# A change to a kernel

A Trainium2 kernel in raw Bass. Each change is traced through the code before it is run; then its result is given, and at the end why.

## The inputs

From the reference program:

~~~python
D_MODEL = 1024
BATCH = 1
SEQ = 256
DEPTH = 2
POOL_WINDOWS = (2, 4, 8, 16)
POOL_GROUPS = len(POOL_WINDOWS)
POOL_GROUP_DIM = D_MODEL // POOL_GROUPS
POOL_WIDTH = POOL_GROUPS * POOL_GROUP_DIM
ATTN_GROUPS = ((128, 1), (512, 4), (2048, 16))
HEADS_PER_GROUP = 4
N_HEADS = HEADS_PER_GROUP * len(ATTN_GROUPS)
HEAD_DIM = D_MODEL // 8
ATTN_WIDTH = N_HEADS * HEAD_DIM
ATTN_OUT = HEADS_PER_GROUP * HEAD_DIM
Q_BLOCK = 64
NEG_INF = -1e30
N_BUCKETS = 32
MAX_DISTANCE = 1024
D_FF = ((8 * D_MODEL // 3 + 255) // 256) * 256
CONV_WIDTH = 3
EPS = 1e-6
SPLITS = [int(s) for s in np.cumsum([POOL_WIDTH, ATTN_WIDTH, ATTN_WIDTH, ATTN_WIDTH, D_MODEL])]
IN_WIDTH = POOL_WIDTH + 3 * ATTN_WIDTH + 2 * D_MODEL
DEPTH_2 = 1
GRID_W = 64
CTX_LEN = 256
HEAD_DIM_2 = D_MODEL // 16
A_HEADS = 4
B_HEADS = 4
C_HEADS = 8
A_WIDTH = A_HEADS * HEAD_DIM_2
B_WIDTH = B_HEADS * HEAD_DIM_2
C_WIDTH = C_HEADS * HEAD_DIM_2
MIX_WIDTH = A_WIDTH + B_WIDTH + C_WIDTH
HGRN_CHUNK = 16
def setup_inputs(seed=0):
    out = dict(first_inputs(seed))
    for name, value in second_inputs(seed + 1).items():
        if name != "x":
            out[name + "_2"] = value
    return out
def setup_inputs(seed=0):
    import zlib
    import numpy as np
    out = dict(_drawn_inputs(seed))
    spreads = {}
    factors = {'pool_scale': 3.872,
     'norm1': 3.139,
     'conv_b': 17.528,
     'rel_bias': 2.947,
     'norm1_gain_2': 7.641,
     'norm2_gain_2': 36.6,
     'b_ada_2': 2.704,
     'hgrn_gn_gain_2': 64.0,
     'rwkv_w_up_2': 32.208,
     'rwkv_a0_2': 8.0,
     'rwkv_kk_scale_2': 64.0,
     'rwkv_k_a_2': 8.0,
     'rwkv_ln_gain_2': 64.0,
     'rwkv_ln_bias_2': 64.0,
     'na_q_gain_2': 64.0,
     'na_k_gain_2': 64.0,
     'na_rpb_2': 64.0,
     'b_router_group_2': 51.848,
     'b_router_expert_2': 64.0,
     'norm2': 5.626,
     'ctx_2': 3.043,
     'c_ctx_2': 4.304,
     'rwkv_w0_2': 8.0}
    for name, (base, spread) in spreads.items():
        noise = np.random.default_rng([zlib.crc32(name.encode()), seed]).standard_normal(out[name].shape)
        drawn = base * np.exp(spread * noise) if base else spread * noise
        out[name] = jnp.asarray(drawn.astype(out[name].dtype))
    for name, factor in factors.items():
        out[name] = (out[name] * factor).astype(out[name].dtype)
    return out
~~~

## The kernel

This version passes the check below. Parts that the changes do not touch are left out, as marked.

~~~python
from contextlib import ExitStack
import numpy as np
import concourse.bass as bass
from concourse import mybir
F32 = mybir.dt.float32
U32 = mybir.dt.uint32
ALU = mybir.AluOpType
ACT = mybir.ActivationFunctionType
AX_X = mybir.AxisListType.X
P = 128
D = 1024
KT = D // P
S = 256
ST = S // P
DEPTH = 2
EPS = 1e-6
NEG = -1e30
SLOTS, SLOTS_X = 4, 12
BLOCK = 4096
DMA_SCRATCH = 1024
R_SIZE = 36360
# ... lines 22 to 24 left out
N_HEADS = HEADS_PER_GROUP * NG
# ... lines 26 to 28 left out
FT = FF // P
# ... lines 30 to 37 left out
    jobs = [("x1", j, "dve") for j in range(4)]
# ... lines 39 to 60 left out
for _name, _j, _e in JOBS:
# ... lines 62 to 83 left out
        for name, j, _ in LAYER_BLOCKS:
# ... lines 85 to 90 left out
NB1 = len(BLOCKS1)
ADA_SETS, ADA_BLOCKS, ADA_COLS = 3, 4, 2048
# ... lines 93 to 95 left out
SPLIT_DOWN = [("down", i) for i in range(FT // 2)]
# ... lines 97 to 99 left out
N_DOWN = len(SPLIT_DOWN)
HALF = 256
# ... lines 102 to 109 left out
    half = N_BUCKETS // 2
# ... lines 111 to 120 left out
        half = window // (2 * dilation)
# ... lines 122 to 135 left out
CTX = 256
T2 = S + CTX
H2 = 64
A_W = 256
# ... lines 140 to 145 left out
N_EXP, PER_GROUP, MG, D_EXP = 32, 8, 4, 512
QUAD = 4
SLOTS_E = P // QUAD
# ... lines 149 to 152 left out
LCH = S // CH
# ... lines 154 to 158 left out
for _name, _n in (("norm1_gain_2", 8), ("rwkv_mu_2", 9), ("rwkv_kk_scale_2", 2),
                  ("rwkv_k_a_2", 2), ("rwkv_r_k_2", 2), ("rwkv_w0_2", 4), ("rwkv_a0_2", 4), ("hgrn_lb_logits_2", 4),
                  ("na_q_gain_2", 1), ("na_k_gain_2", 1), ("mod", 32), ("norm2_gain_2", 8), ("mod_moe", 16)):
    VEC2[_name] = (_r, _n)
    _r += _n
# ... lines 164 to 188 stand in the diff
    return f, b
GROUP_STAGES = ("gates", "products", "MX1", "XMX1", "MX2", "XMX2", "MX3", "XMX3", "MX4", "XMX4", "MX5", "XMX5",
                "G", "H", "Psi")
# ... lines 192 to 196 left out
           ("MX4", 0): (3, 3), ("MX4", 1): (3, 4), ("XMX4", 0): (3, 5), ("XMX4", 1): (3, 6)}
# ... lines 198 to 204 stand in the diff
    for n in range(len(LEVELS)):
        steps += [("level", n), ("proj", beside[n])]
    steps += [("cross", 0), ("proj", ("cv", 3)), ("hsum", 0), ("proj", ("b", 0)), ("hout", 0)]
    steps += [("window", j) for j in range(4)] + [("proj", ("b", 1))] + [("window", j) for j in range(4, 8)]
# ... lines 209 to 214 stand in the diff
        if group_step in PREPARE:
            steps.append(("prepare", PREPARE[group_step]))
# ... lines 217 to 223 left out
def group_jobs(stage, g):
# ... lines 225 to 233 left out
    if stage == "Psi":
        return [("PS", g, "act"), ("GT", g, "act")]
    n = int(stage[-1])
    if stage[0] == "M":
# ... lines 238 to 246 stand in the diff
        elif step == "carry":
# ... lines 248 to 286 left out
JOBS2 = second_plan()
JOB2 = {(name, j): n for n, (name, j, _) in enumerate(JOBS2)}
# ... lines 289 to 299 stand in the diff
    tail = False
    for job in order:
# ... lines 302 to 311 left out
def second_constants():
# ... lines 313 to 325 left out
    base = np.concatenate([blk, id64, rw], axis=1)
# ... lines 327 to 364 left out
        self.eng, self.sem, self.base, self.n = eng, sem, 0, 0
# ... lines 366 to 370 left out
def build(nc, d, out):
    ctx = ExitStack()
    with ctx:
        def sb(name, shape, dt=F32):
            return ctx.enter_context(nc.sbuf_tensor(name, shape, dt))
        def sem(name):
            return ctx.enter_context(nc.semaphore(name))
        def rounded_views(*pieces):
            with ExitStack() as over:
                return [over.enter_context(nc.sbuf_tensor(name, shape, F32R if name[:3] != "gap" else F32))
                        for name, shape in pieces]
        F32R = mybir.dt.float32r
        [w_low] = rounded_views(("w_low", [P, SLOTS, BLOCK]))
        wring = sb("wring", [P, SLOTS, BLOCK])
# ... lines 385 to 391 left out
        x_at = q_at + 2 * N_HEADS * S + ST * AW + 2 * KT * S + 2 * NG * S
        assert x_at == fixed + 3 * FT * S
        _, x_low, w_high = rounded_views(("gap0", [P, x_at]), ("x_low", [P, KT, S]), ("w_high", [P, 2, KT, HALF]))
# ... lines 395 to 400 stand in the diff
            n = int(np.prod(shape))
            v = R[:, at[0]:at[0] + n]
            at[0] += n
            if len(shape) == 1:
                return v
            names = "abcd"[:len(shape)]
            return v.rearrange(f"p ({' '.join(names)}) -> p {' '.join(names)}", **dict(zip(names, shape)))
        bias = part(N_HEADS, 384)
# ... lines 409 to 432 left out
        at[0] = logit_at
# ... lines 434 to 447 left out
        loaded = [sem(f"block_loaded{i}") for i in range(SLOTS_X)]
# ... lines 449 to 520 left out
        def wait_emptied(eng, l, job):
            who, n = EMPTIED[job]
            if who == "act":
                eng.wait_ge(act_emptied, l * N_ACT + n)
# ... lines 525 to 540 stand in the diff
        rbias = part(40)
        gain2 = part(KT)
        mul_rt = part(KT)
# ... lines 544 to 547 left out
        st = part(80)
# ... lines 549 to 554 stand in the diff
        pB_w, pB_a, pB_g = part(T2), part(T2), part(S)
        rstage = R[0:C_HEADS, at[0] - 896:at[0]].rearrange("p (r c) -> p r c", c=P)
        x_area = at[0]
# ... lines 558 to 560 left out
        cq, ck, cv = part(4, S), part(4, T2), part(4, 512)
# ... lines 562 to 565 left out
        halves = attn_c[:, 2 * P + 2 * S + 64:2 * P + 2 * S + 78]
# ... lines 567 to 576 stand in the diff
        nbias = nhank
# ... lines 578 to 583 stand in the diff
        nL = xs[:, 1, :].rearrange("p (b t) -> p b t", b=2)
        ho = xs_flat[:, 0:ST * A_W].rearrange("p (t n) -> p t n", t=ST)
# ... lines 586 to 625 left out
        at[0] = r_area
        NN = part(4, 2, LCH, 64)
        GT = part(4, LCH, 64)
# ... lines 629 to 634 left out
        at[0] = R_SIZE - BLOCK
# ... lines 636 to 647 left out
        at[0] = x_area
        yb, ysq, nSA, bo, gg = part(8, 64), part(8, 64), part(4, LCH, 64), part(8), part(8, 64)
        assert at[0] <= r_area
        at[0] = route_area
# ... lines 652 to 654 left out
        sel1, sel2, m2, order = part(ST, PER_GROUP), part(ST, PER_GROUP), part(ST), part(PER_GROUP)
# ... lines 656 to 665 left out
        at[0] = turn_area
        xg = part(KT, P)
        yg = xg[:, :, :].rearrange("p k s -> p (k s)")
# ... lines 669 to 679 left out
        vec_in, early_in, base_in, late_in, mod_in = sem("vec_in"), sem("early_in"), sem("base_in"), sem("late_in"), sem("mod_in")
        rpb_in, rpb_out, nhank_in, moe_c_in, stored = sem("rpb_in"), sem("rpb_out"), sem("nhank_in"), sem("moe_c_in"), sem("stored")
        full2, moe_full, moe_used = sem("full2"), sem("moe_full"), sem("moe_used")
        act_emptied2 = sem("act_emptied2")
        sumsq2, rms2, shift_mid = sem("sumsq2"), sem("rms2"), sem("shift_mid")
# ... lines 685 to 690 left out
        dve_emptied2 = sem("dve_emptied2")
# ... lines 692 to 705 left out
        def wait_full2(eng, job):
            eng.wait_ge(full2, JOB2[job] + 1)
# ... lines 708 to 715 stand in the diff
            i = expert_slot(m)
            return wring[:, i, :] if i < SLOTS else ring_more[i - SLOTS]
# ... lines 718 to 724 stand in the diff
        def turn(sw_, pair, odd, n, of):
# ... lines 726 to 728 left out
        def mod_col(c, part_of, k):
            m = VEC2["mod"][0] + 16 * c + 8 * part_of + k
            return cols2[:, m:m + 1]
        def shift_parts(j):
            if j == 0:
                return [(pB_r[:, 0, :], 0, S, 0), (pB_r[:, 1, :], S, S, 1)]
# ... lines 735 to 740 stand in the diff
            def source(l, name, j):
# ... lines 742 to 755 left out
            def wait_free(n):
                l, name, j = BLOCKS1[n]
                if name == "ada":
                    sp.wait_ge(ada_used, j + 1)
                elif name == "down" and j < 5:
                    sp.wait_ge(down_used, l * (N_DOWN - 1) + 2 * (j + 1))
                else:
                    wait_full(sp, l, LAST_USE[(name, j)] or ("down", 3))
# ... lines 764 to 767 left out
            def mod_at(part_of, c, ap):
                at_ = (part_of // 2) * P * 512 + (part_of % 2) * 2 * SLOTS_E * 512 + c * 512
                return bass.AP(tensor=mod_dram.tensor, offset=at_, ap=ap)
# ... lines 771 to 778 left out
            def early_load(j):
# ... lines 780 to 826 left out
                elif j == 10:
                    sp.wait_ge(mod_out, 16 * ADA_SETS)
                    for i in range(2):
                        row = VEC2["mod_moe"][0] + 8 * i
# ... lines 831 to 840 stand in the diff
                sp.dma_start(h[:, t, :], d["x"][0, t * P:(t + 1) * P, :]).then_inc(h_in[t], 16)
            gain_row(0, "norm1")
            for n, (l, name, j) in enumerate(BLOCKS1):
                if n >= SLOTS:
                    wait_free(n - SLOTS)
# ... lines 846 to 854 left out
                dst = wring[:, n % SLOTS, 0:size].rearrange("p (k n) -> p k n", k=k)
                if n == 0:
                    sp.dma_start(dst[:, 0:4, :], src[:, 0:4, :]).then_inc(first_in, 16)
                    dst, src = dst[:, 4:8, :], src[:, 4:8, :]
# ... lines 859 to 887 left out
                if (l, name, j) == (1, "k", 1):
# ... lines 889 to 916 stand in the diff
# ... lines 917 to 940 left out
        def _(pe):
# ... lines 942 to 958 left out
            def modulate(l, i):
# ... lines 960 to 964 left out
                ww = w(l, "ada", i, 2, ADA_COLS)
# ... lines 966 to 971 left out
            for l in range(DEPTH):
# ... lines 973 to 989 left out
                def split_rows(name, j, xh, xl, tokens_out=False, low_ready=None, x_parts=None):
# ... lines 991 to 998 left out
                    for k in range(last + 1):
# ... lines 1000 to 1005 left out
                        for m, (ww, xx) in enumerate(((high, xh), (high, xl), (low, xh))):
                            for i in range(2):
                                part_of = slice(i * P, (i + 1) * P)
# ... lines 1009 to 1131 left out
                return bank2(name, j)
# ... lines 1133 to 1171 stand in the diff
                for kk_ in range(2):
                    for t in range(ST):
                        mm = pe.transpose(b[:, kk_ * S + t * P:kk_ * S + t * P + P], src(2 * j + kk_, t), ident[:, :])
                mm.then_inc(full2, 1)
            def heads64(b, chunks, lhs, rhs, start=True, stop=True, out=None, skip=False):
                for c in chunks:
                    for hd in range(2):
                        q = slice(64 * hd, 64 * hd + 64)
                        o = c if out is None else out(c)
                        mm = pe.matmul(b[q, 64 * o:64 * o + 64], lhs(q, c), rhs(q, c), start=start, stop=stop,
                                       skip_group_check=skip)
                return mm
            wait_emptied(pe, DEPTH - 1, ("down", 3))
            pe.wait_ge(ctx_ready, 2)
            for j in range(4):
                turn4("xc", j, lambda k, t: ctxb[:, t, k * P:(k + 1) * P])
# ... lines 1188 to 1195 stand in the diff
                for i, (q_of, k_of, pr, ts, tq) in enumerate(parts):
# ... lines 1197 to 1511 left out
            def expert_turn(sw_, pair, odd):
# ... lines 1513 to 1525 left out
                for m in range(2 * QUAD):
# ... lines 1527 to 1534 left out
                    ww = expert_block(m0 + m).rearrange("p (u k n) -> p u k n", u=QUAD, k=2)
# ... lines 1536 to 1546 left out
                for k in range(D_EXP // P):
                    m = m0 + 2 * QUAD + k
                    pe.wait_ge(loaded[expert_slot(m)], expert_loads(sw_, pair, m))
                    ww = expert_block(m).rearrange("p (u n) -> p u n", u=QUAD)
# ... lines 1551 to 1570 left out
        def _(act_eng):
            a = act_eng
            a.dma_start(ident[:, :], d["c_ident"]).then_inc(ident_in, 16)
            def high(l, n):
                job = SPLITS[n]
                wait_block(a, l, job[0], job[1] // 2)
                if job[0] == "down":
# ... lines 1578 to 1583 stand in the diff
                a.activation(stats[:, 12:14], stats[:, 10:12], ACT.Sqrt).then_inc(rms_ready, 1)
            def first_part(k):
                c = slice(4 * k, 4 * k + 4)
# ... lines 1587 to 1599 left out
            for l in range(DEPTH):
# ... lines 1601 to 1653 left out
                for g in range(4):
                    b = bank[JOB[("pool", g)] % 4]
                    wait_full(a, l, ("pool", g))
                    for kk in range(2):
                        k = 2 * g + kk
                        ins = a.activation(x_high[:, k, :], b[:, kk * S:(kk + 1) * S], ACT.Copy,
                                           scale=cols[:, V_PS + k:V_PS + k + 1])
# ... lines 1661 to 1689 left out
                for j in range(11):
# ... lines 1691 to 1693 left out
                    for kk in range(2):
                        f = 2 * j + kk
                        a.activation(act[:, f, :], b[:, kk * S:(kk + 1) * S], ACT.Identity,
                                     scale=cols[:, V_CW + FT + f:V_CW + FT + f + 1],
                                     bias=cols[:, V_CB + f:V_CB + f + 1]).then_inc(conv_mid, 1)
# ... lines 1699 to 1707 left out
                for j in range(11, FT):
# ... lines 1709 to 1712 left out
                    if l == DEPTH - 1 and j == 16:
                        a.wait_ge(early_in, 16 * N_EARLY_DMA)
                        for t in range(ST):
                            a.activation((gmix, gmoe)[t], ctxb[:, t, :], ACT.Square, accum_out=st[:, 4 + t:5 + t]).then_inc(sumsq2, 1)
                    if l == DEPTH - 1 and j == 18:
                        a.wait_ge(ms2, 1)
                        a.activation(st[:, 8:10], st[:, 6:8], ACT.Sqrt).then_inc(rms2, 1)
# ... lines 1720 to 1725 stand in the diff
                    a.wait_ge(down_used, l * (N_DOWN - 1) + N_DOWN - 1)
                    high(l + 1, 0)
            for j in range(4):
                t, c = j // 2, slice((j % 2) * 512, (j % 2 + 1) * 512)
                wait_emptied(a, DEPTH - 1, ("down", j))
                a.activation(junk2[:, 0:512], h[:, t, c], ACT.Square, accum_out=st[:, j:j + 1]).then_inc(sumsq2, 1)
                a.wait_ge(hn_ready, j + 1)
                a.activation(junk2[:, 512:1024], xs[:, t, c], ACT.Square, accum_out=st[:, 48 + j:49 + j]).then_inc(sumsq2, 1)
                a.wait_ge(sumsq2, 2 * j + 4)
            a.wait_ge(ms2, 2)
            a.activation(st[:, 20:24], st[:, 16:20], ACT.Sqrt).then_inc(rms2, 1)
# ... lines 1737 to 1758 stand in the diff
                elif name in ("ff", "fb"):
                    f, kx = (fF, kF) if name == "ff" else (fB, kB)
                    b = full_bank((name, j))
                    a.activation(kx[:, j, :], b, ACT.Sigmoid, scale=-1.0)
                    a.activation(f[:, j, :], b, ACT.Sigmoid).then_inc(act_emptied2, 1)
                elif name == "ai":
                    take((name, j), ai[:, 2 * j:2 * j + 2, :], split=2)
                elif name == "ag":
# ... lines 1767 to 1779 stand in the diff
                    L = nL[:, i % 2, :]
                    a.wait_ge(nneg_ready, i + 1)
                    a.activation(L, L, ACT.Exp, bias=st[:, o:o + 1], accum_out=st[:, o + 1:o + 2]).then_inc(nprob_ready, 1)
# ... lines 1783 to 1826 left out
            for step, g in MIXER_STEPS:
                if step == "proj":
                    if g == ("b", 0):
# ... lines 1830 to 1835 stand in the diff
                elif step == "cross":
                    for j in range(2):
                        take(("cross", j), ATx[:, j, :, :, :].rearrange("p d r s -> p (d r) s"), split=4)
                elif step == "hsum":
                    for t in range(2):
                        take(("ho", t), ho[:, t, :], n=A_W)
                        wait_emptied2(a, ("ho", t))
# ... lines 1843 to 1877 left out
            a.activation(ysq[:, :, :], yb[:, :, :], ACT.Square).then_inc(ysq_ready, 1)
# ... lines 1879 to 1881 left out
            a.dma_start(moe_c, d["c2_moe"][:, 0:2 * P + S // SLOTS_E]).then_inc(moe_c_in, 16)
            a.dma_start(slot_no, d["c2_moe"][:, 2 * P + S // SLOTS_E:]).then_inc(moe_c_in, 16)
            for j in range(4):
# ... lines 1885 to 1891 stand in the diff
# ... lines 1892 to 1894 left out
            for t in range(ST):
                a.activation(xs[:, t, :].rearrange("p (k q) -> p k q", k=KT), h[:, t, :].rearrange("p (q k) -> p k q", k=KT),
                             ACT.Copy, scale=st[:, 30 + t:31 + t]).then_inc(xs3_ready, 1)
# ... lines 1898 to 1902 left out
            def expert_turn(sw_, pair, odd):
                m0 = odd * TURN_BLOCKS
                a.wait_ge(moe_full, turn(sw_, pair, odd, 1, 8))
                for i in range(4):
                    ins = a.activation(xg[:, i, :], banks8[0][:, i * P:(i + 1) * P], ACT.Identity,
                                       scale=mulT[:, 2, i:i + 1], bias=mod2[:, 0, i:i + 1])
# ... lines 1909 to 1922 left out
        def _(v):
# ... lines 1924 to 1964 left out
            def low(l, n):
                job = SPLITS[n]
                wait_high(v, l, job)
                if job[0] == "down":
                    v.tensor_tensor(down_rows(l, job[1], w_low), down_rows(l, job[1], wring), down_high(l, job[1]).bitcast(F32),
                                    ALU.subtract).then_inc(w_low_ready, 1)
# ... lines 1971 to 1976 stand in the diff
# ... lines 1977 to 1979 left out
                v.tensor_tensor(half_block(0, ("u", 0), w_low)[:, c, :], half_block(0, ("u", 0), wring)[:, c, :],
                                high_of(0, ("u", 0)).bitcast(F32)[:, c, :], ALU.subtract).then_inc((first_low, w_low_ready)[k], 1)
# ... lines 1982 to 2013 left out
            for l in range(DEPTH):
# ... lines 2015 to 2150 left out
                for j in range(11, FT):
# ... lines 2152 to 2159 left out
                    if l == DEPTH - 1 and j == 17:
                        v.wait_ge(sumsq2, 2)
                        v.tensor_scalar(st[:, 6:8], st[:, 4:6], 1.0 / D, EPS, ALU.mult, ALU.add).then_inc(ms2, 1)
                    if l == DEPTH - 1 and j == 19:
                        v.wait_ge(rms2, 1)
                        chain(v.reciprocal(st[:, 10:12], st[:, 8:10]))
                        for t in range(ST):
# ... lines 2167 to 2172 stand in the diff
                if l < DEPTH - 1:
# ... lines 2174 to 2185 left out
            v.wait_ge(sumsq2, 10)
# ... lines 2187 to 2189 left out
            chain(v.tensor_scalar(st[:, 18:20], st[:, 54:56], 1.0 / D, None, ALU.mult))
            v.scalar_tensor_tensor(st[:, 18:20], st[:, 16:18], EPS, st[:, 18:20], ALU.mult, ALU.add).then_inc(ms2, 1)
# ... lines 2192 to 2210 stand in the diff
            v.wait_ge(early_in, 16 * N_EARLY_DMA)
            v.scalar_tensor_tensor(mulT[:, 2, :], mod2[:, 1, :], 1.0, gain2, ALU.add, ALU.mult).then_inc(mul_ready, 1)
# ... lines 2213 to 2311 left out
            def group_step(stage, g):
# ... lines 2313 to 2346 left out
                elif stage[0] == "X":
                    n = int(stage[-1])
                    if n < 5:
                        v.tensor_tensor(w.X[:, :, :], w.X[:, :, :], b3(("XU", 8 * g + n)), ALU.subtract)\
                            .then_inc(dve_emptied2, 1)
                    v.tensor_tensor(w.XT[:, :, :], w.XT[:, :, :], b3(("XTU", 8 * g + n)), ALU.subtract)\
                        .then_inc(dve_emptied2, 1)
                    wait_emptied2(v, ("XTU", 8 * g + n))
                    if n < 5:
                        v.memset(st[:, 63:64], 0.0).then_inc(mt_ready, 1)
# ... lines 2357 to 2363 stand in the diff
                    chain(v.memset(zeros, 0.0))
# ... lines 2365 to 2372 left out
                    v.tensor_tensor(Kd[:, 0, :, :], kF[:, :, S:T2], XS[:, :, :], ALU.mult).then_inc(kc_ready, 1)
                    v.tensor_tensor(Kd[:, 1, :, :], kB[:, :, S:T2], XP[:, :, :], ALU.mult).then_inc(kc_ready, 1)
                    v.tensor_tensor(Ksum[:, :, :], kF[:, :, 0:S], kB[:, :, 0:S], ALU.add).then_inc(ksum_ready, 1)
                    v.wait_ge(kc_ready, 2)
# ... lines 2377 to 2382 stand in the diff
                        b = full_bank(("hs", j))
                        v.tensor_tensor(hst[:, j, :, :], b[:, 0:A_W].rearrange("p (r m) -> p r m", r=2),
                                        ones_blk.unsqueeze(1).broadcast_to([P, 2, P]), ALU.mult).then_inc(dve_emptied2, 1)
# ... lines 2386 to 2526 left out
            for j in range(4):
# ... lines 2528 to 2533 stand in the diff
                if j % 2 == 1:
# ... lines 2535 to 2537 left out
            v.wait_ge(sumsq2, 14)
# ... lines 2539 to 2731 left out
~~~

## The check

Each version is built for the chip and then run in the instruction-level simulator with its race detector on. The run must end, and the outputs must be finite and agree with the reference within bounds. A version can fail by a data race, a semaphore race, a deadlock, NaN or inf, wrong values, a read of memory that it has not written, or a refusal by the build. The simulator fills memory that was never written with NaN and refuses most reads of bytes that still belong to an earlier tile.

## Change 1, to the kernel above

~~~diff
--- before.py
+++ after.py
@@ -164,25 +164,25 @@
 N_VEC2 = _r
 N_VEC2_DMA = 17
 BACK = (4, 7, 2, 3)
-BLOCKS2 = [("w_in_2", c, n) for c, n in ((0, 512), (512, 512), (1024, 256), (2432, 512), (2944, 512), (3456, 512),
-                                         (1280, 512), (1792, 512), (2304, 128))]
-N_BASE_DMA, N_EARLY_DMA, N_MOD_DMA = 13, 3, 4
+IN2 = [(0, 256), (1024, 256), (256, 256), (512, 256), (768, 256), (2432, 256), (2688, 256), (2944, 256), (3200, 256),
+       (3456, 256), (3712, 256), (1280, 256), (1536, 256), (1792, 256), (2048, 256), (2304, 128)]
+BLOCKS2 = [("w_out_2", 512 * j, 512) for j in range(2)]
+N_BASE_DMA, N_EARLY_DMA, N_MOD_DMA = 13, 3, 2
 EXPERT_ORDER = (4, 2, 3, 5, 6, 7, 8, 0, 9, 1, 10, 11)
-BLOCKS2 += [("w_out_2", 512 * j, 512) for j in range(2)]
-SLOT2 = [0, 1, 0, 1, 0, 1, 0, 1, 0] + [0, 1]
-TURN2 = [SLOT2[:n + 1].count(SLOT2[n]) for n in range(len(BLOCKS2))]
-B_WOUT = 9
-BEFORE2 = [("ff", 1), ("ai", 1), ("ag", 0), ("cq", 1), ("ck", 3), ("cv", 3), ("b", 2), ("GT", 3), ("GT", 3)]
-PROJ_C = {("aq", 0): (0, (0, P), S), ("ff", 0): (0, (2 * P,), 2 * S), ("ff", 1): (0, (3 * P,), 2 * S),
-          ("fb", 0): (1, (0,), 2 * S), ("fb", 1): (1, (P,), 2 * S),
-          ("cq", 0): (3, (0, P), S), ("cq", 1): (3, (2 * P, 3 * P), S),
-          ("b", 0): (6, (0, P), S), ("b", 1): (6, (2 * P,), 2 * S), ("b", 2): (6, (3 * P,), 2 * S),
-          ("b", 3): (7, (0,), 2 * S), ("b", 4): (7, (P,), 2 * S), ("b", 5): (7, (2 * P,), 2 * S),
-          ("b", 6): (7, (3 * P,), 2 * S), ("b", 7): (8, (0,), S)}
-PROJ_C.update({("ck", j): (4, (j * P,), 2 * S) for j in range(4)})
-PROJ_T = {("ai", j): (1, (2 * j, 2 * j + 1), 2 * P, 4 * P) for j in range(2)}
-PROJ_T.update({("ag", 0): (2, (0, 1), 0, 2 * P)})
-PROJ_T.update({("cv", j): (5, (j,), 0, 4 * P) for j in range(4)})
+AREAS2 = (48, 6832, 17664, 23744, 27840)
+IN_CHANNELS = {("aq", 0): (0, (0, P)), ("ff", 0): (2, (0,)), ("ff", 1): (2, (P,)), ("fb", 0): (3, (0,)), ("fb", 1): (3, (P,)),
+               ("cq", 0): (5, (0, P)), ("cq", 1): (6, (0, P)), ("ck", 0): (7, (0,)), ("ck", 1): (7, (P,)),
+               ("ck", 2): (8, (0,)), ("ck", 3): (8, (P,)), ("b", 0): (11, (0, P)), ("b", 1): (12, (0,)), ("b", 2): (12, (P,)),
+               ("b", 3): (13, (0,)), ("b", 4): (13, (P,)), ("b", 5): (14, (0,)), ("b", 6): (14, (P,)), ("b", 7): (15, (0,))}
+ONLY_S = (("aq", 0), ("cq", 0), ("cq", 1), ("b", 0), ("b", 7))
+IN_TOKENS = {("ag", 0): (1, (0, 1)), ("ai", 0): (4, (0, 1)), ("ai", 1): (4, (2, 3))}
+IN_TOKENS.update({("cv", j): (9 + j // 2, (2 * (j % 2), 2 * (j % 2) + 1)) for j in range(4)})
+LAST_JOB = {n: job for table in (IN_CHANNELS, IN_TOKENS) for job, (n, _) in table.items()}
+HOME2 = "EXGECGECGECEFEFE"
+TAKEN_FROM = {2: None, 3: ("aq", 0), 4: ("xc", 3), 5: ("ff", 1), 6: ("fb", 1), 7: ("ai", 1), 8: ("cq", 0), 9: ("cq", 1),
+              10: ("ck", 1), 11: ("cv", 1), 12: ("ho", 1), 13: ("b", 0), 14: ("b", 2), 15: ("b", 4)}
+SPLIT_BEHIND = {("aq", 0): 3, ("ag", 0): 4, ("ff", 1): 5, ("fb", 1): 6, ("ai", 1): 7, ("cq", 0): 8, ("ck", 0): 9, ("ck", 1): 10,
+                ("cv", 1): 11, ("b", 0): 13, ("b", 2): 14, ("b", 4): 15}
 def step_chunks(i):
     f = (4 + i) if i < 4 else i - 4
     b = (7 - i) if i < 4 else 7 - i
@@ -198,7 +198,7 @@
 def inverse_inputs(g, n):
     return 10 * (g // 2) + 2 * (n - 1) + g % 2 + 1
 def mixer_steps():
-    steps = [("proj", job) for job in (("aq", 0), ("ff", 0), ("ff", 1), ("fb", 0), ("fb", 1), ("ai", 0), ("ai", 1), ("ag", 0),
+    steps = [("proj", job) for job in (("aq", 0), ("ag", 0), ("ff", 0), ("ff", 1), ("fb", 0), ("fb", 1), ("ai", 0), ("ai", 1),
                                        ("cq", 0), ("cq", 1))]
     steps += [("carry", 0), ("diag", 0)]
     beside = [("ck", j) for j in range(4)] + [("cv", j) for j in range(3)]
@@ -209,6 +209,16 @@
     steps += [("qsum", 0), ("proj", ("b", 2)), ("ksq", 0), ("proj", ("b", 3)), ("qnorm", 0), ("early", 0), ("proj", ("b", 4)), ("rope", 0),
               ("knorm", 0), ("rope", 1), ("vtok", 0), ("proj", ("b", 5)), ("rope", 2), ("kunit", 0), ("proj", ("b", 6)),
               ("rope", 3), ("proj", ("b", 7)), ("kunit", 1), ("bstart", 0)]
+    with_splits = []
+    for step, g in steps:
+        with_splits.append((step, g))
+        if step == "proj" and g in SPLIT_BEHIND:
+            with_splits.append(("split", SPLIT_BEHIND[g]))
+            if g == ("fb", 1):
+                with_splits.append(("carry_in", 0))
+        if step == "hsum":
+            with_splits.append(("split", 12))
+    steps = with_splits
     i = 0
     for n, group_step in enumerate(GROUP_STEPS):
         steps.append(("group", group_step))
@@ -238,9 +248,8 @@
         return [("T1", 8 * g + n, "act")]
     return ([("XU", 8 * g + n, "dve")] if n < 5 else []) + [("XTU", 8 * g + n, "dve")]
 def second_plan():
-    both = ("act", "dve")
     jobs = [("vec", 0, "dve")]
-    jobs += [("xc", j, both[j % 2]) for j in range(4)] + [("xl", j, both[j % 2]) for j in range(4)]
+    jobs += [("xc", j, "dve") for j in range(4)] + [("xl", j, "dve") for j in range(4)]
     for step, g in MIXER_STEPS:
         if step == "proj":
             jobs.append(g + ("dve" if g[0] == "b" else "act",))
@@ -289,11 +298,12 @@
 assert len(JOB2) == len(JOBS2)
 EMPTIED2 = {}
 _count = {"act": 0, "dve": 0}
-for _name, _j, _e in JOBS2:
+EMPTIED_ORDER = JOBS2[0:1] + JOBS2[5:9] + JOBS2[1:5] + JOBS2[9:]
+for _name, _j, _e in EMPTIED_ORDER:
     _count[_e] += 1
     EMPTIED2[(_name, _j)] = (_e, _count[_e])
 def second_banks():
-    order = [job[:2] for job in JOBS2 if job[0] != "wout"]
+    order = [job[:2] for job in EMPTIED_ORDER if job[0] != "wout"]
     for j, after in enumerate((("st", 3), ("st", 4), ("gg", 0), ("gg", 0))):
         order.insert(order.index(after) + 1 + (j == 3), ("wout", j))
     bank, earlier, last, n = {}, {}, {}, 0
@@ -395,6 +405,15 @@
         _, a_low, a_high = rounded_views(("gap1", [P, fixed + FT * S]), ("a_low", [P, FT, S]), ("a_high", [P, FT, S]))
         _, at_high, at_low = rounded_views(("gap2", [P, q_at]), ("at_high", [P, HEADS_PER_GROUP, S]),
                                            ("at_low", [P, HEADS_PER_GROUP, S]))
+        of_e, of_c, of_f, of_hT, of_g = AREAS2
+        half = KT * HALF
+        _, in_f = rounded_views(("gap8", [P, of_f + 4 * T2 + 192]), ("in_f", [P, KT, HALF]))
+        _, in_e, _, in_c, _, in_x, _, hT_low, in_g, _, hT_high = rounded_views(
+            ("gap3", [P, of_e]), ("in_e", [P, KT, HALF]), ("gap4", [P, of_c - of_e - half]), ("in_c", [P, KT, HALF]),
+            ("gap5", [P, of_f + 4 * T2 - of_c - half]), ("in_x", [P, KT, HALF]),
+            ("gap6", [P, of_hT - of_f - 4 * T2 - half]), ("hT_low", [P, KT, T2]), ("in_g", [P, KT, HALF]),
+            ("gap7", [P, R_SIZE - BLOCK - of_g - half]), ("hT_high", [P, KT, T2]))
+        high_in = {"E": in_e, "C": in_c, "F": in_f, "X": in_x, "G": in_g}
         R = sb("R", [P, R_SIZE])
         at = [0]
         def part(*shape):
@@ -525,16 +544,18 @@
             else:
                 eng.wait_ge(dve_emptied, l * N_DVE + n)
         at[0] = 0
-        gmoe = part(D)
         mod2 = part(2, KT)
         mulT = part(3, KT)
+        at[0] += -at[0] % 16
+        e_area = at[0]
+        gmoe = part(D)
         turn_area = at[0]
+        gmix = part(D)
         base = part(P + 64 + 18 * 64)
         ones_blk, id64 = base[:, 0:P], base[:, P:P + 64]
         rw_mask = base[:, P + 64:P + 64 + 18 * 64].rearrange("p (m t) -> p m t", t=64)
         mixtok = part(ST, 768)
         cols2 = part(N_VEC2)
-        gmix = part(D)
         lng = part(2, 64)
         lnb = part(2, 64)
         hgain = part(A_W)
@@ -549,6 +570,7 @@
         lb = part(6, 4)
         mu2 = part(2, 9)
         kam = part(2)
+        at[0] += -at[0] % 16
         route_area = at[0]
         pB_r, pB_k, pB_v = part(2, S), part(2, T2), part(2, T2)
         ctxb = R[:, at[0] - 2 * S - 4 * T2:at[0] - 2 * S - 4 * T2 + ST * D].rearrange("p (t n) -> p t n", t=ST)
@@ -567,10 +589,13 @@
         spread_of = attn_c[0:8, 2 * P + 2 * S + 78:]
         a_area = at[0]
         aq = part(2, S)
-        fF, fB, kF, kB = part(2, T2), part(2, T2), part(2, T2), part(2, T2)
+        at[0] += -at[0] % 16
+        f_area = at[0]
+        fF, kF, fB, kB = part(2, T2), part(2, T2), part(2, T2), part(2, T2)
         ai, ag = part(4, A_W), part(2, A_W)
         hg_mask = part(len(LEVELS) * 2 * P // 4).bitcast(mybir.dt.uint8).rearrange("p (m t) -> p m t", t=P)
         junk2 = R[:, a_area:a_area + D]
+        at[0] += -at[0] % 16
         hT = part(KT, T2)
         n_area = at[0]
         nhank = part(C_HEADS, 6, 64)
@@ -578,6 +603,12 @@
         Hn = part(4, LCH, 64)
         ones, wr_sum = part(P), part(36)
         assert at[0] <= R_SIZE - BLOCK, at[0]
+        assert (e_area, route_area, f_area, n_area - KT * T2, n_area) == AREAS2, (e_area, route_area, f_area, n_area - KT * T2, n_area)
+        def raw2(n, ring):
+            o, width = (n % 2) * (BLOCK // 2), IN2[n][1]
+            return ring[:, n % 4 // 2, o:o + KT * width].rearrange("p (k n) -> p k n", k=KT)
+        def high2(n):
+            return high_in[HOME2[n]][:, :, 0:IN2[n][1]]
         xs_flat = xs[:, :, :].rearrange("p t n -> p (t n)")
         mixT = xs[:, :, :].rearrange("p t (a s) -> p (t a) s", s=S)
         reset = xs[:, 0, :].rearrange("p (d t) -> p d t", d=2)
@@ -708,8 +739,14 @@
         def wait_emptied2(eng, job):
             who, n = EMPTIED2[job]
             eng.wait_ge(act_emptied2 if who == "act" else dve_emptied2, n)
-        def wait_block2(eng, n):
-            eng.wait_ge(loaded[SLOT2[n]], 16 * (NB1 // SLOTS + TURN2[n]))
+        high2_ready, low2_ready, hT_ready, gmul_in = sem("high2_ready"), sem("low2_ready"), sem("hT_ready"), sem("gmul_in")
+        hT_act, hT_dve = sem("hT_act"), sem("hT_dve")
+        def wait_wout(eng, half):
+            eng.wait_ge(loaded[half], 16 * (NB1 // SLOTS + 6))
+        def sem_of_in2(n):
+            return loaded[n // 2 if n < 4 else n % 4]
+        def loads_of_in2(n):
+            return 16 * (NB1 // SLOTS + (2 if n < 4 else n // 4 + 2 * (n % 4 < 2)))
         def expert_slot(m):
             return EXPERT_ORDER[m % SLOTS_X]
         def expert_block(m):
@@ -718,7 +755,7 @@
         def expert_loads(sw_, pair, m):
             each = 16 * 2 * TURN_BLOCKS // SLOTS_X
             i = expert_slot(m)
-            earlier_loads = NB1 // SLOTS + SLOT2.count(i) if i < SLOTS else 0
+            earlier_loads = NB1 // SLOTS + (6, 6, 3, 3)[i] if i < SLOTS else 0
             return sw_ * (TURNS // 2 * each) + pair * each + 16 * (earlier_loads + m // SLOTS_X + 1)
         def used_by(sw_, pair, m):
             return sw_ * (TURNS * TURN_BLOCKS) + pair * (2 * TURN_BLOCKS) + (SLOTS_X + m)
@@ -735,6 +772,8 @@
             if j < 5:
                 return [((pB_k, pB_v)[(j - 1) // 2][:, (j - 1) % 2, :], 0, T2, 1 + j)]
             return [((pB_w, pB_a, pB_g)[j - 5], 0, (T2, T2, S)[j - 5], 1 + j)]
+        def w2(half):
+            return wring[:, half, :].rearrange("p (k n) -> p k n", k=KT)
         block = ctx.enter_context(nc.Block())
         @block.sync
         def _(sp):
@@ -831,10 +870,6 @@
                         sp.dma_start(vrows[row:row + 8, :], mod_at(3 + i, 0, [[SLOTS_E * 512, 2], [P, 4], [1, P]])).then_inc(vec_in, 16)
                     for i in range(2):
                         sp.dma_start(mod2[:, i, :], mod_at(3 + i, 0, [[SLOTS_E * 512, 2], [KT, 64], [1, KT]])).then_inc(mod_in, 16)
-                    sp.wait_ge(sumsq2, 2)
-                    for i in range(2):
-                        sp.dma_start((gmix, gmoe)[i].rearrange("p (q n) -> p q n", q=2),
-                                     mod_at(2 + 3 * i, 0, [[0, P], [SLOTS_E * 512, 2], [1, 512]])).then_inc(mod_in, 16)
             def gain_row(l, name):
                 sp.dma_start(grow, bass.AP(tensor=d[name].tensor, offset=l * D, ap=[[0, P], [1, D]])).then_inc(gain_in, 16)
             for t in range(ST):
@@ -889,28 +924,34 @@
                     set_out(1)
                 if l == 1 and name == "up":
                     early_load(j)
-            def load2(n):
-                name, c, width = BLOCKS2[n]
-                dst = wring[:, SLOT2[n], 0:KT * width].rearrange("p (k n) -> p k n", k=KT)
-                sp.dma_start(dst, d[name][0].rearrange("(k p) n -> p k n", p=P)[:, :, c:c + width])\
-                    .then_inc(loaded[SLOT2[n]], 16)
-            for n in range(len(BLOCKS2)):
-                if n < 2:
-                    wait_free(NB1 - SLOTS + n)
-                else:
-                    wait_full2(sp, BEFORE2[n - 2])
-                load2(n)
-                if n == 1:
+            w_in2 = d["w_in_2"][0].rearrange("(k p) n -> p k n", p=P)
+            for n, (c, width) in enumerate(IN2):
+                if n in (0, 2):
+                    wait_free(NB1 - SLOTS + n // 2)
+                elif n > 3:
+                    wait_full2(sp, LAST_JOB[n - 4])
+                if n == 5:
+                    sp.wait_ge(high2_ready, 3)
+                sp.dma_start(raw2(n, wring), w_in2[:, :, c:c + width]).then_inc(sem_of_in2(n), 16)
+                if n == 3:
                     sp.wait_ge(layer_done, DEPTH)
                     sp.dma_start(attn_c, d["c2_attn"]).then_inc(late_in, 16)
                     sp.dma_start(hg_mask.rearrange("p m t -> p (m t)"), d["c2_levels"]).then_inc(late_in, 16)
-                if n == 2:
+                if n == 12:
                     sp.wait_ge(rpb_out, 16)
                     for q in range(2):
                         for r in range(6):
                             src = bass.AP(tensor=rpb_dram.tensor, offset=(1 - q + r) * P,
                                           ap=[[1, 64], [7 * P, C_HEADS], [1, 64]])
                             sp.dma_start(nhank[64 * q:64 * q + 64, :, r, :], src).then_inc(nhank_in, 16)
+            wait_full2(sp, ("b", 7))
+            for i in range(2):
+                sp.dma_start((gmix, gmoe)[i].rearrange("p (q n) -> p q n", q=2),
+                             mod_at(2 + 3 * i, 0, [[0, P], [SLOTS_E * 512, 2], [1, 512]])).then_inc(gmul_in, 16)
+            wait_full2(sp, ("GT", 3))
+            for half in range(2):
+                name, c, width = BLOCKS2[half]
+                sp.dma_start(w2(half), d[name][0].rearrange("(k p) n -> p k n", p=P)[:, :, c:c + width]).then_inc(loaded[half], 16)
             gates_d = [d[x].rearrange("a g e k n -> (a g e) k n") for x in ("w_exp_gate_2", "w_exp_up_2", "w_exp_down_2")]
             def load_pair(sw_, pair):
                 for odd in range(2):
@@ -1133,39 +1174,34 @@
             def mix_out(j, ks, last):
                 half, t = j // 2, j % 2
                 if not last:
-                    wait_block2(pe, B_WOUT + half)
+                    wait_wout(pe, half)
                     b = open_bank("wout", j)
                 else:
                     assert done2[0] == JOB2[("wout", j)]
                     done2[0] += 1
                     b = bank2("wout", j)
                 for k in ks:
-                    mm = pe.matmul(b[:, :], mixT[:, k, t * P:(t + 1) * P], w2(B_WOUT + half)[:, k, :],
+                    mm = pe.matmul(b[:, :], mixT[:, k, t * P:(t + 1) * P], w2(half)[:, k, :],
                                    start=not last and k == ks[0], stop=last and k == ks[-1], skip_group_check=True)
                 if last:
                     mm.then_inc(full2, 1)
             done2 = [1]
-            def w2(n):
-                width = BLOCKS2[n][2]
-                return wring[:, SLOT2[n], 0:KT * width].rearrange("p (k n) -> p k n", k=KT)
             def project(name, j):
-                in_channels = (name, j) in PROJ_C
-                n = (PROJ_C if in_channels else PROJ_T)[(name, j)][0]
-                wait_block2(pe, n)
+                job, in_channels = (name, j), (name, j) in IN_CHANNELS
+                n, tiles = (IN_CHANNELS if in_channels else IN_TOKENS)[job]
+                pe.wait_ge(low2_ready, n + 1)
                 b = fill(name, j)
-                if in_channels:
-                    _, tiles, width = PROJ_C[(name, j)]
-                    for i, c in enumerate(tiles):
-                        for k in range(KT):
-                            mm = pe.matmul(b[:, i * width:(i + 1) * width], w2(n)[:, k, c:c + P], hT[:, k, 0:width],
-                                           start=k == 0, stop=k == KT - 1)
-                else:
-                    _, toks, c0, c1 = PROJ_T[(name, j)]
-                    width = c1 - c0
-                    for i, t in enumerate(toks):
-                        for k in range(KT):
-                            mm = pe.matmul(b[:, i * width:(i + 1) * width], hT[:, k, t * P:(t + 1) * P],
-                                           w2(n)[:, k, c0:c1], start=k == 0, stop=k == KT - 1)
+                ww = (high2(n), raw2(n, w_low))
+                width = (S if job in ONLY_S else T2) if in_channels else 2 * P
+                for k in range(KT):
+                    if k % 2 == 0 and job in (("aq", 0), ("ff", 0)):
+                        wait_emptied2(pe, ("xl" if name == "aq" else "xc", k // 2))
+                    for m, (wx, xx) in enumerate(((ww[0], hT_high), (ww[0], hT_low), (ww[1], hT_high))):
+                        for i, c in enumerate(tiles):
+                            left, right = (wx[:, k, c:c + P], xx[:, k, 0:width]) if in_channels else \
+                                (xx[:, k, c * P:(c + 1) * P], wx[:, k, :])
+                            mm = pe.matmul(b[:, i * width:(i + 1) * width], left, right, start=k == 0 and m == 0 and i == 0,
+                                           stop=k == KT - 1 and m == 2, skip_group_check=True)
                 mm.then_inc(full2, 1)
             def turn4(name, j, src):
                 b = fill(name, j)
@@ -1188,8 +1224,6 @@
             pe.wait_ge(xs2_ready, 2)
             for j in range(4):
                 turn4("xl", j, lambda k, t: xs[:, t, k * P:(k + 1) * P])
-            wait_emptied2(pe, ("xl", 2))
-            wait_emptied2(pe, ("xl", 3))
             def level(name, j, par, parts):
                 b = fill(name, j)
                 q = slice(64 * par, 64 * par + 64)
@@ -1578,6 +1612,11 @@
                     a.activation(down_high(l, job[1]), down_rows(l, job[1], wring), ACT.Copy).then_inc(w_high_ready, 1)
                 else:
                     a.activation(high_of(l, job), half_block(l, job, wring), ACT.Copy).then_inc(w_high_ready, 1)
+            def high_in2(n):
+                a.wait_ge(sem_of_in2(n), loads_of_in2(n))
+                if n >= 3:
+                    wait_full2(a, TAKEN_FROM[n])
+                a.activation(high2(n), raw2(n, wring), ACT.Copy).then_inc(high2_ready, 1)
             def root(l, n):
                 m = 2 * l + n
                 a.wait_ge(ms_ready, m + 1)
@@ -1720,6 +1759,8 @@
                 split_act(N_DOWN - 1)
                 a.activation(stats[:, 24:25], stats[:, 25:26], ACT.Sqrt)
                 for i in range(2, N_DOWN):
+                    if l == DEPTH - 1 and i == N_DOWN - 1:
+                        high_in2(0)
                     a.wait_ge(down_used, l * (N_DOWN - 1) + i - 1)
                     high(l, SPLIT[("down", i)])
                 if l < DEPTH - 1:
@@ -1737,22 +1778,31 @@
             def full_bank(job):
                 wait_full2(a, job)
                 return bank2(*job)
-            def x2_evac(name, dst, w, mul, add):
+            def x2_evac(name, c, first):
+                part_of = slice(0, S) if c == 0 else slice(S, T2)
+                def rounded(j):
+                    a.activation(hT_high[:, 2 * j:2 * j + 2, part_of], hT[:, 2 * j:2 * j + 2, part_of], ACT.Copy).then_inc(hT_ready, 1)
                 for j in (0, 2):
                     b = full_bank((name, j))
                     for kk_ in range(2):
                         k = 2 * j + kk_
-                        ins = a.activation(dst(k), b[:, kk_ * S:(kk_ + 1) * S], ACT.Identity,
-                                           scale=mul(k), bias=add(k))
-                    ins.then_inc(act_emptied2, 1)
+                        ins = a.activation(hT[:, k, part_of], b[:, kk_ * S:(kk_ + 1) * S], ACT.Identity,
+                                           scale=mulT[:, c, k:k + 1], bias=mod_col(c, 0, k))
+                    ins.then_inc(hT_act, 1)
+                    a.wait_ge(hT_act, (first + j) // 2 + 1)
+                    rounded(j)
+                    a.wait_ge(hT_dve, (first + j) // 2 + 1)
+                    rounded(j + 1)
             def take(job, dst, func=ACT.Copy, scale=1.0, n=512, split=None):
                 b = full_bank(job)[:, 0:n]
                 if split:
                     b = b.rearrange("p (c s) -> p c s", c=split)
                 a.activation(dst, b, func, scale=scale).then_inc(act_emptied2, 1)
             a.wait_ge(mul_ready, 1)
-            x2_evac("xc", lambda k: hT[:, k, S:T2], S, lambda k: mulT[:, 1, k:k + 1], lambda k: mod_col(1, 0, k))
-            x2_evac("xl", lambda k: hT[:, k, 0:S], S, lambda k: mulT[:, 0, k:k + 1], lambda k: mod_col(0, 0, k))
+            high_in2(1)
+            x2_evac("xl", 0, 0)
+            high_in2(2)
+            x2_evac("xc", 1, 4)
             def project(name, j):
                 if name == "aq":
                     take((name, j), aq[:, :, :], split=2)
@@ -1767,13 +1817,16 @@
                     take((name, j), ag[:, :, :], ACT.Silu, split=2)
                 elif name == "cq":
                     take((name, j), cq[:, 2 * j:2 * j + 2, :], split=2)
+                elif name == "cv":
+                    t, c = 2 * (j % 2), slice((j // 2) * 256, (j // 2 + 1) * 256)
+                    take((name, j), cv[:, t:t + 2, c], split=2)
                 elif name == "b":
                     b = full_bank((name, j))
                     for dst, o, n, m in shift_parts(j):
                         ins = a.activation(dst, b[:, o:o + n], ACT.Copy, scale=mu2[:, 0, m:m + 1])
                     ins.then_inc(shift_mid, 1)
                 else:
-                    take((name, j), (ck, cv)[name == "cv"][:, j, :])
+                    take((name, j), ck[:, j, :])
             def near(i):
                 if i < 16:
                     o = 64 + 3 * (i % 4)
@@ -1830,6 +1883,8 @@
                         a.wait_ge(base_in, 16 * N_BASE_DMA)
                         a.wait_ge(rpb_out, 16)
                     project(*g)
+                elif step == "split":
+                    high_in2(g)
                 elif step == "carry":
                     for j in range(2):
                         take(("kcT", j), kcT[:, j, :, :], split=2)
@@ -1885,7 +1940,7 @@
                 half, t = j // 2, j % 2
                 wait_emptied2(a, ("wout", j))
                 o = 40 + 2 * t + half
-                a.activation(yg[:, 0:512], h[:, t, half * 512:(half + 1) * 512], ACT.Square, accum_out=st[:, o:o + 1])\
+                a.activation(base[:, 768:1280], h[:, t, half * 512:(half + 1) * 512], ACT.Square, accum_out=st[:, o:o + 1])\
                     .then_inc(sumsq2, 1)
                 take(("hx", j), h2T[:, 4 * half:4 * half + 4, t * P:(t + 1) * P], split=4)
                 a.wait_ge(sumsq2, 11 + j)
@@ -1971,6 +2026,9 @@
                 else:
                     v.tensor_tensor(half_block(l, job, w_low), half_block(l, job, wring), high_of(l, job).bitcast(F32),
                                     ALU.subtract).then_inc(w_low_ready, 1)
+            def low_in2(n):
+                v.wait_ge(high2_ready, n + 1)
+                v.tensor_tensor(raw2(n, w_low), raw2(n, wring), high2(n).bitcast(F32), ALU.subtract).then_inc(low2_ready, 1)
             def first_part(k):
                 c = slice(4 * k, 4 * k + 4)
                 if k == 0:
@@ -2167,6 +2225,8 @@
                             v.tensor_scalar(ctxb[:, t, :], ctxb[:, t, :], st[:, 10 + t:11 + t], None, ALU.mult).then_inc(ctx_ready, 1)
                 split_act(N_DOWN - 1)
                 for i in range(2, N_DOWN):
+                    if l == DEPTH - 1 and i == N_DOWN - 1:
+                        low_in2(0)
                     low(l, SPLIT[("down", i)])
                     if l == DEPTH - 1 and i == 4:
                         second_vectors()
@@ -2192,19 +2252,27 @@
             def full_bank(job):
                 wait_full2(v, job)
                 return bank2(*job)
-            def x2_evac(name, dst, mul, add):
+            def x2_evac(name, c, first):
+                part_of = slice(0, S) if c == 0 else slice(S, T2)
                 for j in (1, 3):
                     b = full_bank((name, j))
                     for kk_ in range(2):
                         k = 2 * j + kk_
-                        ins = v.tensor_scalar(dst(k), b[:, kk_ * S:(kk_ + 1) * S], mul(k), add(k), ALU.mult, ALU.add)
-                    ins.then_inc(dve_emptied2, 1)
+                        ins = v.tensor_scalar(hT[:, k, part_of], b[:, kk_ * S:(kk_ + 1) * S], mulT[:, c, k:k + 1], mod_col(c, 0, k),
+                                              ALU.mult, ALU.add)
+                    ins.then_inc(hT_dve, 1)
+                for j in range(4):
+                    v.wait_ge(hT_ready, first + j + 1)
+                    v.tensor_tensor(hT_low[:, 2 * j:2 * j + 2, part_of], hT[:, 2 * j:2 * j + 2, part_of],
+                                    hT_high[:, 2 * j:2 * j + 2, part_of].bitcast(F32), ALU.subtract).then_inc(dve_emptied2, 1)
             v.wait_ge(rms2, 2)
             chain(v.reciprocal(st[:, 24:28], st[:, 20:24]))
             for t in range(ST):
                 v.tensor_scalar(xs[:, t, :], xs[:, t, :], st[:, 26 + t:27 + t], None, ALU.mult).then_inc(xs2_ready, 1)
-            x2_evac("xc", lambda k: hT[:, k, S:T2], lambda k: mulT[:, 1, k:k + 1], lambda k: mod_col(1, 0, k))
-            x2_evac("xl", lambda k: hT[:, k, 0:S], lambda k: mulT[:, 0, k:k + 1], lambda k: mod_col(0, 0, k))
+            x2_evac("xl", 0, 0)
+            low_in2(1)
+            low_in2(2)
+            x2_evac("xc", 1, 4)
             for t in range(ST):
                 chain(v.scalar_tensor_tensor(h[:, t, :], h[:, t, :], st[:, 24 + t:25 + t], normf, ALU.mult, ALU.mult))
             v.wait_ge(mod_in, 16 * N_MOD_DMA)
@@ -2357,7 +2425,9 @@
             for step, g in MIXER_STEPS:
                 if step == "proj" and g[0] == "b":
                     shift(g[1])
-                elif step == "carry":
+                elif step == "split":
+                    low_in2(g)
+                elif step == "carry_in":
                     v.wait_ge(base_in, 16 * N_BASE_DMA)
                     v.wait_ge(late_in, 32)
                     wait_full2(v, ("xl", 3))
@@ -2377,6 +2447,7 @@
                     v.memset(XS[:, :, :], 1.0)
                     v.memset(XP[:, :, :], 1.0).then_inc(xp_ready, 1)
                     v.wait_ge(xp_ready, 1)
+                elif step == "carry":
                     wait_full2(v, ("kcT", 1))
                     level_f(0)
                     for j in range(2):
@@ -2528,6 +2599,8 @@
                 half, t = j // 2, j % 2
                 tm = mixtok[:, :, :].rearrange("p t n -> p (t n)")[:, 0:512]
                 c = slice(half * 512, half * 512 + 512)
+                if j == 0:
+                    v.wait_ge(gmul_in, 32)
                 chain(v.tensor_tensor(tm, full_bank(("wout", j)), gmix[:, c], ALU.mult))
                 v.tensor_tensor(h[:, t, c], h[:, t, c], tm, ALU.add).then_inc(dve_emptied2, 1)
                 wait_emptied2(v, ("wout", j))
~~~

### Trace

1. Hunks in order.
 - Tables: nine input blocks become sixteen `IN2` pieces of 256 columns (the last 128), with `HOME2`, `TAKEN_FROM`, `LAST_JOB`, `SPLIT_BEHIND`. `N_MOD_DMA` 4 to 2.
 - `mixer_steps`: `ag` moves behind `aq`; "split" and "carry_in" steps appear.
 - `second_plan` and `EMPTIED_ORDER`: xc and xl go wholly to the DVE count, xl counted first; bank order follows.
 - Rounded views `in_e`, `in_c`, `in_x`, `in_g`, `in_f`, `hT_low`, `hT_high` over R; gmoe, gmix, base, fF..kB move.
 - Semaphores `high2_ready`, `low2_ready`, `hT_ready`, `gmul_in`, `hT_act`, `hT_dve`; new load counts.
 - SP: new loads, gmix/gmoe loads moved behind ("b",7), w_out behind ("GT",3).
 - PE: `project` makes three products per k. ACT/DVE: high and low splits, new `x2_evac`, junk output moved to `base[:, 768:1280]`, DVE wait on `gmul_in`.

2. Layout. mod2 16 + mulT 24 = 40, aligned to 48, so `e_area` = 48. gmoe is 48..1072, gmix 1072..2096, and `in_e` is 48..2096: exactly those two. `route_area` 6832 starts pB_r; `in_c` 6832..8880 is the ctxb range, since ctxb starts 2S+4·T2 = 2560 behind the end of pB_v. From f_area 17664: 4096 + ai 1024 + ag 512 brings 23296. hT at 23744 leaves 448 for hg_mask, which is seven levels of 64, matching `beside` with its seven entries. hT 4096 wide gives 27840 = n_area. The builder asserts these five values. `in_x` 19712..21760 is fB and kB; `in_f` is 19904..21952. `in_g` 27840..29888 is on nhank. `hT_high` fills 32264..36360. `hT_low` sits exactly on hT, so the subtraction is in place, element on element.

3. Column mapping. Old ff at 256 and 384 is now piece 2 (256) at 0 and P. fb at 512 is piece 3; ai at 768 is piece 4; ag 1024 is piece 1; cq 2432/2688 are pieces 5/6; ck 2944/3200; cv 3456/3712; b from 1280 through 2304. All agree. cv job j holds tokens 2(j%2), +1 and channels of half j//2; `take` writes `cv[:, t:t+2, c]` with split=2, the same arrangement.

4. Do load counts hold? Pieces 0,1 raise `loaded[0]`, 2,3 raise `loaded[1]`; each waiter asks base+2, hence both landed. n=4: loaded[0], 1+2=3. n=5: loaded[1], 3. n=6: loaded[2], 1. n=12: loaded[0], 5. n=15: loaded[3], 3. Totals 5,5,3,3; w_out makes 6,6, matching `wait_wout` and `(6, 6, 3, 3)`. Could piece 5 fill the wait of piece 2? `sp.wait_ge(high2_ready, 3)` stands before it. Piece 4 waits for aq, which needs xl evacuation, which ACT starts after `high_in2(1)`. Later loads on one semaphore come after the preceding piece was used: 8 waits ai1, the last job of 4. Each count has one meaning.

5. Raw ring reuse. n=4 goes to slot 0 low after `LAST_JOB[0]` = aq; n=5 to slot 0 high after ag; n=6 after ff1; n=9 after cq0; n=15 after b0. w_low and wring share bytes, so the low part overwrites the raw one; DVE waits `high2_ready` n+1 first and PE waits `low2_ready` n+1.

6. Homes. E: 0,3,6,9,11,13,15 with takers aq, fb1, cq1, cv1, b0, b4, each the last job of the preceding E piece. C: 4 after xc3, 7 after ai1, 10 after ck1. G: 2,5,8 after ff1, cq0. F: 12 after ho1, 14 after b2. X: piece 1 alone; fB is first written after fb0 is full, behind ag on PE. pB_r is written after b0, behind cv3. nhank DMA at n==12 follows `LAST_JOB[8]` = ck3, so G is dead. DVE reads of each home finished before that piece's matmul.

7. Early piece 0. `high_in2(0)` runs at i=10 while down matmuls remain. SP waits down block 2: down_used ≥ 10+6 = 16. ACT has issued highs through split 9, so PE can reach 16; no cycle. It writes 48..2096, last touched by ACT's own Square at j==16, whose `sumsq2` is behind ms2 ≥ 1, waited at j==18. Its w_low bytes are the freed slot 0. Pieces 1 and 2 follow ACT's wait on ("down", 3), so the first part's matmuls are over.

8. Is there a deadlock among the splits? Piece 6: load waits ff1, high waits fb1, placed behind fb1. Piece 8: load waits ai1, placed behind cq0. Piece 10: load waits cq1, high waits ck1, behind ck1. Piece 12: load ck3, high ho1, behind hsum. Piece 14: load cv3, high b2. Piece 15: load b0, high b4, first needed by b7. Every dependence points backward in PE order.

9. `x2_evac` counts. xl: ACT j=0 raises hT_act to 1 and waits 1, waits hT_dve 1; j=2 makes 2 and 2. xc: first=4 gives 3, then 4. `hT_ready` rises in order 0..3 and DVE waits first+j+1. Each dve_emptied2 increment comes after ACT's rounding, thus after either engine's PSUM read. Order on DVE is vec, xl four, xc four, as EMPTIED_ORDER counts. full2 keeps PE's order, xc before xl. With eight rotating banks xc3 would share only vec's bank; the assignment's lines are left out.

10. `project` waits: aq waits xl per pair of k; ag uses tokens 0,1, inside S, covered by aq; ff0 waits xc. The removed PE waits on xl are replaced by these. PSUM start only at k=0,m=0,i=0: the Trainium skill's PSUM page says this clears the whole bank's bits, so tile i=1 overwrites first, then accumulates. Both operands are F32R views written by ACT/DVE under those names.

11. gmix and gmoe are rewritten after b7, past the last `in_e` use, with two DMAs reaching 32 on `gmul_in`; DVE waits 32. mod_in has two DMAs left, equal to N_MOD_DMA. xg now covers gmix, so the Square junk went to base 768..1280, the mask range, used after wout. Other turn-area members behind xg are left out.

12. "carry_in" moves DVE preparation to after fb1. It keeps base_in, late_in and xl3 waits; lines between that wait for kB, and the homes of Kd and XS, are left out. Later HGRN readers keep their kc/ksum semaphores. The arrays at `R_SIZE - BLOCK` that could meet `hT_high` before b7 are left out as well.

13. Weighing: no printed line yields a fault. The riskiest new access is `high_in2` into borrowed R areas, above all `in_e` during the last down matmuls, closed by ms2 and the asserts on AREAS2; next is `hT_high` over unseen overlays. The forecast is a pass, with a data race over an unseen overlay as the main remaining risk.

Verdict before the run: it passes the check (chance of passing: 77 in 100).

### Result

The version passed the check. It also gave the right result on a Trainium2 chip.

## Why change 1 passed

A near version failed with a semaphore race:

~~~text
SemaphoreRace: SP (I-327) increments semaphore 101:block_loaded1 from 400 to 416 and is not ordered after Activation (I-13219)'s wait for it >= 400, which can be met by SP (I-319) (incremented it to 384), SP (I-320) (incremented it to 400) and also by SP (I-320) (incremented it to 400) and this update: on hardware the wait may pass after either.
~~~

From that version to this one:

~~~diff
--- before.py
+++ after.py
@@ -408,8 +408,9 @@
         of_e, of_c, of_f, of_hT, of_g = AREAS2
         half = KT * HALF
-        _, in_e, _, in_c, _, in_f, in_x, _, hT_low, in_g, _, hT_high = rounded_views(
+        _, in_f = rounded_views(("gap8", [P, of_f + 4 * T2 + 192]), ("in_f", [P, KT, HALF]))
+        _, in_e, _, in_c, _, in_x, _, hT_low, in_g, _, hT_high = rounded_views(
             ("gap3", [P, of_e]), ("in_e", [P, KT, HALF]), ("gap4", [P, of_c - of_e - half]), ("in_c", [P, KT, HALF]),
-            ("gap5", [P, of_f - of_c - half]), ("in_f", [P, KT, HALF]), ("in_x", [P, KT, HALF]),
-            ("gap6", [P, of_hT - of_f - 2 * half]), ("hT_low", [P, KT, T2]), ("in_g", [P, KT, HALF]),
+            ("gap5", [P, of_f + 4 * T2 - of_c - half]), ("in_x", [P, KT, HALF]),
+            ("gap6", [P, of_hT - of_f - 4 * T2 - half]), ("hT_low", [P, KT, T2]), ("in_g", [P, KT, HALF]),
             ("gap7", [P, R_SIZE - BLOCK - of_g - half]), ("hT_high", [P, KT, T2]))
         high_in = {"E": in_e, "C": in_c, "F": in_f, "X": in_x, "G": in_g}
@@ -930,4 +931,6 @@
                 elif n > 3:
                     wait_full2(sp, LAST_JOB[n - 4])
+                if n == 5:
+                    sp.wait_ge(high2_ready, 3)
                 sp.dma_start(raw2(n, wring), w_in2[:, :, c:c + width]).then_inc(sem_of_in2(n), 16)
                 if n == 3:
@@ -1938,5 +1941,5 @@
                 wait_emptied2(a, ("wout", j))
                 o = 40 + 2 * t + half
-                a.activation(yg[:, 0:512], h[:, t, half * 512:(half + 1) * 512], ACT.Square, accum_out=st[:, o:o + 1])\
+                a.activation(base[:, 768:1280], h[:, t, half * 512:(half + 1) * 512], ACT.Square, accum_out=st[:, o:o + 1])\
                     .then_inc(sumsq2, 1)
                 take(("hx", j), h2T[:, 4 * half:4 * half + 4, t * P:(t + 1) * P], split=4)
~~~

The easiest place to break is `loaded[1]`. Pieces 2 and 3 share it, and `loads_of_in2(2)` asks for 16·(23 + 2) = 400, taking 23 for `NB1 // SLOTS` from the message (384 − 16 = 368). Piece 5 raises the same semaphore. Its other wait, `wait_full2(sp, LAST_JOB[n - 4])`, is for ("ag", 0). That job needs `low2_ready` at 2 and the earlier aq, hence pieces 0 and 1 and the xl evacuation. Nothing in it proves that pieces 2 and 3 have landed, or that ACT has passed its wait in `high_in2(2)`, which stands behind `x2_evac("xl", 0, 0)`.

The near version lacks `sp.wait_ge(high2_ready, 3)`. Its message shows the gap: increments to 384 and 400 (likely pieces 2 and 3), ACT's wait for 400, and SP's unordered increment to 416 (likely piece 5). With the line, ACT's third rounding, and so its wait, precedes piece 5's load. Rule, for DMA loads that share one semaphore: an increment that a wait does not count must be ordered after that wait, or after the increments that the wait counts; here it was ordered after neither, and that is the race.

Piece 4 needs no such line: aq needs xl, whose ACT evacuation follows `high_in2(1)`.

The near diff also moves `in_f` and takes the Square output off `yg`, whose bytes are now gmix. No message printed here concerns either.

The trace in hindsight. The forecast was right. Step 4 decided it: it asked whether piece 5 could fill piece 2's wait and closed that with `sp.wait_ge(high2_ready, 3)`, the line that the near version lacks. Recounted, loads on the four semaphores are 5, 5, 3, 3, then 6, 6 with w_out; areas 48, 6832, 17664, 23744, 27840 agree, as do the home and load orders. Step 7's "10+6 = 16" rests on left-out block and `FF` lines; step 2's seven levels follow from the asserted areas (23744 − 23296 = 448 = 7·64), and `beside` agrees. Step 9's bank rotation and steps 11 and 12's overlays also rest on left-out lines. The pass settles those doubts for the simulator run; the chip run gave the right result.

To carry over. When several DMA loads are repacked onto one semaphore, check for each later load that its issue is ordered after every engine's wait for the earlier count, or after the landing of the loads which that wait counts, and not only after the matmul that frees its buffer.
